# A change to a kernel

A Trainium2 kernel in Tile for eight cores. Each change is traced through the code before it is run; then its result is given, and at the end why.

## The inputs

From the reference program:

~~~python
D_MODEL = 1024
BATCH = 1
SEQ = 1024
DEPTH = 2
CHUNK = 64
HEAD_DIM = 64
A_Q_HEADS = 8
A_KV_HEADS = 2
A_WINDOW = 128
A_WINDOW_CHUNKS = A_WINDOW // CHUNK
B_HEADS = 8
SB_BLOCK = 128
C_HEADS = 16
C_LEFT_CHUNKS = 8
C_REL_CLIP = 256
C_REL_SIZE = (CHUNK - 1) + C_REL_CLIP + 1
T5_BUCKETS = 32
T5_MAX_DIST = 128
N_GROUPS = 4
EXPERTS_PER_GROUP = 8
N_EXPERTS = N_GROUPS * EXPERTS_PER_GROUP
D_EXPERT = 512
MOE_TOP_K = 2
MOE_BLOCK = 128
DEEPNORM_ALPHA = (2 * DEPTH) ** 0.25
DEEPNORM_BETA = (8 * DEPTH) ** -0.25
LN_EPS = 1e-5
NEG_INF = -1e30
N_EVEN = (DEPTH + 1) // 2
N_ODD = DEPTH // 2
A_Q_W = A_Q_HEADS * HEAD_DIM
A_KV_W = A_KV_HEADS * HEAD_DIM
B_W = B_HEADS * HEAD_DIM
AB_SPLIT_SIZES = (A_Q_W, A_KV_W, A_KV_W, B_W, B_W, B_W)
AB_IN = sum(AB_SPLIT_SIZES)
AB_OUT = A_Q_W + B_W
C_W = C_HEADS * HEAD_DIM
kernel_name = "hybrid_swa_stickbreak_chunkattn_hmoe"
_drawn_inputs = setup_float32
def setup_float32(seed: int = 0) -> dict:
    key = jax.random.key(0)
    ks = jax.random.split(key, 18)
    f32 = jnp.float32
    nrm = lambda k, shape, sc: jax.random.normal(k, shape, f32) * sc
    return {
        "x": nrm(ks[0], (BATCH, SEQ, D_MODEL), 1.0),
        "ab_w_in": nrm(ks[1], (N_EVEN, D_MODEL, AB_IN), D_MODEL ** -0.5),
        "ab_w_out": nrm(ks[2], (N_EVEN, AB_OUT, D_MODEL), AB_OUT ** -0.5 * DEEPNORM_BETA),
        "ab_sinks": nrm(ks[3], (N_EVEN, A_Q_HEADS), 0.5),
        "t5_bias": nrm(ks[4], (T5_BUCKETS, A_Q_HEADS), 0.5),
        "c_w_in": nrm(ks[5], (N_ODD, D_MODEL, 3 * C_W), D_MODEL ** -0.5),
        "c_w_out": nrm(ks[6], (N_ODD, C_W, D_MODEL), C_W ** -0.5 * DEEPNORM_BETA),
        "c_rel_bias": nrm(ks[7], (N_ODD, C_HEADS, C_REL_SIZE), 0.5),
        "ln_gain": 1.0 + nrm(ks[8], (DEPTH, 2, D_MODEL), 0.02),
        "ln_bias": nrm(ks[9], (DEPTH, 2, D_MODEL), 0.02),
        "moe_w_group": nrm(ks[10], (DEPTH, D_MODEL, N_GROUPS), D_MODEL ** -0.5),
        "moe_b_group": nrm(ks[11], (DEPTH, N_GROUPS), 0.01),
        "moe_w_router": nrm(ks[12], (DEPTH, N_GROUPS, D_MODEL, EXPERTS_PER_GROUP), D_MODEL ** -0.5),
        "moe_b_router": nrm(ks[13], (DEPTH, N_GROUPS, EXPERTS_PER_GROUP), 0.01),
        "moe_w_gate": nrm(ks[14], (DEPTH, N_EXPERTS, D_MODEL, D_EXPERT), D_MODEL ** -0.5),
        "moe_w_up": nrm(ks[15], (DEPTH, N_EXPERTS, D_MODEL, D_EXPERT), D_MODEL ** -0.5),
        "moe_w_down": nrm(ks[16], (DEPTH, N_EXPERTS, D_EXPERT, D_MODEL), D_EXPERT ** -0.5 * DEEPNORM_BETA),
    }
def setup_float32(seed=0):
    import zlib
    import numpy as np
    out = dict(_drawn_inputs(seed))
    spreads = {}
    factors = {'ab_sinks': 25.416,
     'c_rel_bias': 2.957,
     'moe_b_group': 17.033,
     'moe_b_router': 7.258,
     't5_bias': 2.956}
    for name, (base, spread) in spreads.items():
        noise = np.random.default_rng([zlib.crc32(name.encode()), seed]).standard_normal(out[name].shape)
        drawn = base * np.exp(spread * noise) if base else spread * noise
        out[name] = jnp.asarray(drawn.astype(out[name].dtype))
    for name, factor in factors.items():
        out[name] = (out[name] * factor).astype(out[name].dtype)
    return out
def setup_inputs():
    return {k: jnp.asarray(v).astype(jnp.bfloat16) for k, v in setup_float32(0).items()}
~~~

## The kernel

This version passes the check below. Parts that the changes do not touch are left out, as marked.

~~~python
import numpy as np
import ml_dtypes
import concourse.bass as bass
import concourse.tile as tile
from concourse import mybir
from concourse.kernels.custom_comms.mesh import (
    tile_mesh_allgather_device,
    tile_mesh_alltoall_device,
    tile_mesh_einops_device,
)
ACT = mybir.ActivationFunctionType
ALU = mybir.AluOpType
AX = mybir.AxisListType
BF = mybir.dt.bfloat16
F32 = mybir.dt.float32
F16 = mybir.dt.float16
U32 = mybir.dt.uint32
RG = [list(range(8))]
NEG = -1e30
ALPHA = float((2 * 2) ** 0.25)
EPS = 1e-5
IA = 1.0 / ALPHA
C = 24
NE = 4
M = NE * C
def input_shard_spec():
    every = ("core_a", "core_b", "hbm")
    return {
        "moe_w_gate": (None, every, None, None),
        "moe_w_up": (None, every, None, None),
        "moe_w_down": (None, every, None, None),
    }
def _t5_bucket(rel):
    nb, max_exact = 16, 8
    ret = np.where(rel > 0, nb, 0)
    n = np.abs(rel)
    nf = np.maximum(n, 1).astype(np.float32)
    large = max_exact + (
        np.log(nf / np.float32(max_exact)) / np.float32(np.log(128 / max_exact)) * np.float32(nb - max_exact)
    ).astype(np.int32)
    large = np.minimum(large, nb - 1)
    return ret + np.where(n < max_exact, n, large)
def _constants():
    p = np.arange(128)
    ident = np.eye(128)
    tri = -(p[:, None] >= p[None, :]).astype(np.float32)
    nones = -np.ones((128, 128))
    upper = (p[:, None] < p[None, :]).astype(np.float32)
    anti = (p[:, None] + p[None, :] == 127).astype(np.float32)
    onehot = np.zeros((128, 384))
    r = np.arange(383)
    onehot[_t5_bucket(r - 255), r] = 1.0
    return np.concatenate([ident, tri, nones, upper, anti, onehot], axis=1).astype(ml_dtypes.bfloat16)
def kernel(tc, ins, outs):
    nc = tc.nc
    pid = nc.partition_id()
    x_in, out = ins["x"], outs[0]
    ctx = []
    def enter(guard):
        obj = guard.__enter__()
        ctx.append(guard)
        return obj
    const = enter(tc.sbuf_pool(name="const", bufs=1))
    wpool = enter(tc.sbuf_pool(name="wpool", bufs=2))
    pools = [wpool, wpool]
    keep = enter(tc.sbuf_pool(name="keep", bufs=1))
    psum = enter(tc.psum_pool(name="psum", bufs=4))
    def pbank(shape, dtype=F32, name="pbank"):
        return psum.tile(shape, dtype, name=name, tag="b1", bufs=2)
    def pbig(shape, dtype=F32, name="pbig"):
        return psum.tile(shape, dtype, name=name, tag="big", bufs=3)
    def after(inst, *others):
        for o in others:
            tc.add_manual_dep(
                inst.ins,
                o.ins.name,
                mybir.DependencyInfo(mybir.DependencyClass.Sync, mybir.DependencyReason.DATA),
                reason="bulk loads behind the small ones",
            )
    def act_set(name, pin=True):
        ins_ = nc.scalar.preload_act_table_set(name)
        if pin:
            tc.keep_in_program_order(ins_)
        return ins_
    act_set("softplus")
    flip = [0]
    fence = []
    def evac(dst, src, scale=None):
        flip[0] ^= 1
        if flip[0]:
            if scale is None:
                nc.vector.tensor_copy(dst, src)
            else:
                nc.vector.tensor_scalar_mul(dst, src, scale)
        elif scale is None:
            nc.scalar.copy(dst, src)
        else:
            nc.scalar.mul(dst, src, scale)
    cst = const.tile([128, 1024], BF, name="cst")
    nc.sync.dma_start(out=cst[:], in_=nc.inline_tensor(_constants(), name="cst_table")[:, :])
    ident, tri, nones, upper, anti = (cst[:, i * 128 : (i + 1) * 128] for i in range(5))
    oh5 = cst[0:32, 640 : 640 + 383]
    dram = enter(tc.tile_pool(name="dram", bufs=1, space=bass.MemoryType.DRAM))
    ph0 = tc.sbuf_pool(name="ph0", bufs=1)
    p0 = ph0.__enter__()
    wo = p0.tile([128, 8, 1024], BF, name="wo")
    qkvt = [p0.tile([128, 1024], BF, name=n) for n in ("qT", "kT")] + [p0.tile([128, 8, 128], BF, name="v")]
    yT = p0.tile([128, 1024], BF, name="yT")
    outer0 = p0
    ph0a = tc.sbuf_pool(name="ph0a", bufs=1)
    p0 = ph0a.__enter__()
    xT = p0.tile([128, 8, 1024], BF, name="xT")
    wqk = p0.tile([128, 8, 384], BF, name="wqk")
    ph0x = tc.sbuf_pool(name="ph0x", bufs=1)
    p0 = ph0x.__enter__()
    xin = p0.tile([128, 8, 1024], BF, name="xin")
    w_ab = ins["ab_w_in"][0].rearrange("(t p) n -> p t n", p=128)
    kvh = pid // 4
    def load_x(lo, hi):
        for t in range(lo, hi):
            nc.sync.dma_start(out=xin[:, t, :], in_=x_in[0, t * 128 : (t + 1) * 128, :])
    def load_wab(*cols):
        for dst, src in cols:
            nc.sync.dma_start(out=wqk[:, :, dst : dst + 64], in_=w_ab[:, :, bass.ds(src, 64)])
# ... lines 125 to 128 left out
    xown = const.tile([128, 1024], BF, name="xown")
    nc.sync.dma_start(out=xown[:], in_=x_in[0, bass.ds(pid * 128, 128), :])
    sink = const.tile([128, 1], BF, name="sink")
    nc.gpsimd.dma_start(out=sink[:], in_=ins["ab_sinks"][0:1, bass.ds(pid, 1)].partition_broadcast(128))
    t5c = const.tile([32, 1], BF, name="t5c")
    nc.gpsimd.dma_start(out=t5c[:], in_=ins["t5_bias"][:, bass.ds(pid, 1)])
    rel = const.tile([128, 2, 3], BF, name="rel")
    for h in range(2):
        for kt in range(3):
# ... lines 138 to 142 left out
    wr = const.tile([128, 2, 8, 40], BF, name="wr")
    rb = const.tile([1, 2, 40], BF, name="rb")
    ones1 = const.tile([1, 128], BF, name="ones1")
# ... lines 146 to 157 left out
    w1 = const.tile([128, 8, 384], BF, name="w1")
    w_c = ins["c_w_in"][0].rearrange("(t p) n -> p t n", p=128)
    nhalf = const.tile([128, 1], F32, name="nhalf")
    nc.vector.memset(nhalf[:], -0.5)
    iota = const.tile([128, 8 * M], F16, name="iota")
    nc.gpsimd.iota(iota[:], pattern=[[1, 8 * M]], base=0, channel_multiplier=0, allow_small_or_imprecise_dtypes=True)
    lnt = {}
    def load_ln(l, *behind):
        for nm in ("ln_gain", "ln_bias"):
            lnt[nm] = keep.tile([128, 2, 1024], BF, name=nm)
            dma = nc.sync.dma_start(
                out=lnt[nm][:].rearrange("p k n -> p (k n)"),
                in_=ins[nm][l : l + 1].rearrange("o k n -> o (k n)").partition_broadcast(128),
            )
            after(dma, *behind)
    load_ln(0)
    def load_weights(l, experts, *behind):
        tiles = []
        for e in experts:
            g = pools[e // 2].tile([128, 8, 512], BF, name="wg", tag="wg")
            u = pools[e // 2].tile([128, 8, 512], BF, name="wu", tag="wu")
            d = pools[e // 2].tile([128, 4, 1024], BF, name="wd", tag="wd")
            for dst, nm in ((g, "moe_w_gate"), (u, "moe_w_up"), (d, "moe_w_down")):
                dma = nc.sync.dma_start(out=dst[:], in_=ins[nm][l, e].rearrange("(t p) f -> p t f", p=128))
                after(dma, *behind)
            tiles.append((g, u, d))
        return tiles
    def toeplitz(name, vec, width, n):
        buf = dram.tile([128, width], BF, name=name + "_d")
        nc.gpsimd.dma_start(out=buf[:], in_=vec)
        res = const.tile([128, n], BF, name=name)
        b = buf[:]
        src = bass.AP(b.tensor, b.offset + 127, [[width - 1, 128], [1, n]])
        fence.append(nc.gpsimd.dma_start(out=res[:], in_=src))
        return res
    qdone = [None]
    def project_qk(tiles, w, h, rhs_of, which=(0, 1)):
        for i, dst in [(k, tiles[k]) for k in which]:
            ps = pbank([128, 512])
            for d in range(8):
                nc.tensor.matmul(
                    ps[:], lhsT=w[:, d, i * 128 : (i + 1) * 128], rhs=rhs_of(d, h), start=d == 0, stop=d == 7
                )
            if i == 0:
                qdone[0] = nc.scalar.mul(dst[:, h * 512 : (h + 1) * 512], ps[:], 0.125)
            else:
                nc.vector.tensor_copy(dst[:, h * 512 : (h + 1) * 512], ps[:])
    def project_v(tiles, w, lhs_of):
        for t2 in range(2):
            ps = pbank([128, 4, 128])
            for t in range(4):
                for d in range(8):
                    nc.tensor.matmul(
                        ps[:, t, :], lhsT=lhs_of(d, t2 * 4 + t), rhs=w[:, d, 256:384], start=d == 0, stop=d == 7
                    )
            evac(tiles[2][:, t2 * 4 : t2 * 4 + 4, :], ps[:])
    def transpose_x(t2):
        pt = pbig([128, 2, 8, 128], BF, name="pt")
        for t in range(2):
            for d in range(8):
                nc.tensor.transpose(pt[:, t, d, :], xin[:, 2 * t2 + t, d * 128 : (d + 1) * 128], ident)
        for t in range(2):
            o = (2 * t2 + t) * 128
            evac(xT[:, :, o : o + 128], pt[:, t])
    biasC = []
    def bias_tables():
        t5b = const.tile([32, 128], BF, name="t5b")
        nc.vector.tensor_copy(t5b[:], t5c[:].to_broadcast([32, 128]))
        pv = pbank([128, 383])
        nc.tensor.matmul(pv[:], lhsT=t5b[:], rhs=oh5, start=True, stop=True)
        vec5 = p0.tile([128, 383], BF, name="vec5")
        nc.vector.tensor_copy(vec5[:], pv[:])
        biasA = toeplitz("biasA", vec5[:], 383, 256)
        nc.gpsimd.memset(biasA[0:64, 0:64], NEG)
        nc.gpsimd.memset(biasA[0:64, 192:256], NEG)
        nc.gpsimd.memset(biasA[64:128, 0:128], NEG)
        negt = const.tile([128, 128], BF, name="negt")
        nc.vector.memset(negt[:], NEG)
        for h in range(2):
            vecc = p0.tile([128, 767], BF, name=f"vecc{h}")
            pv2 = pbank([128, 320])
            for kt in range(3):
                n = 128 if kt < 2 else 64
                relb = p0.tile([128, 128], BF, name=f"relb{h}{kt}")
                nc.vector.tensor_copy(relb[0:n, :], rel[0:n, h, kt : kt + 1].to_broadcast([n, 128]))
                r0 = 702 - 128 * kt - (n - 1) - 383
                nc.tensor.matmul(
                    pv2[:, r0 : r0 + n], lhsT=relb[0:n, :], rhs=anti[0:n, 128 - n : 128], start=True, stop=True
                )
            nc.vector.tensor_copy(vecc[:, 383:703], pv2[:])
            nc.vector.tensor_copy(vecc[:, 0:383], vecc[:, 383:384].to_broadcast([128, 383]))
            nc.vector.memset(vecc[:, 703:767], 0.0)
            bc = toeplitz(f"biasC{h}", vecc[:], 767, 640)
            nc.gpsimd.memset(bc[0:64, 576:640], NEG)
            nc.gpsimd.memset(bc[64:128, 0:64], NEG)
            biasC.append(bc)
        return biasA, negt
    x_cols = lambda d, h: xT[:, d, h * 512 : (h + 1) * 512]
    with tc.manual_schedule(engines={mybir.EngineType.PE, mybir.EngineType.DVE, mybir.EngineType.Activation}):
        transpose_x(0)
        transpose_x(1)
        project_qk(qkvt, wqk, 0, x_cols)
        transpose_x(2)
        transpose_x(3)
        project_qk(qkvt, wqk, 1, x_cols, (0,))
        biasA, negt = bias_tables()
        project_qk(qkvt, wqk, 1, x_cols, (1,))
    qT, kT, v = qkvt
    for k in range(2):
        dma = nc.sync.dma_start(
            out=wo[64 * k : 64 * k + 64, :, :],
            in_=ins["ab_w_out"][0, 512 * k : 512 * k + 512, :].rearrange("(r p) n -> p r n", p=64),
        )
        after(dma, *fence)
    weights = load_weights(0, (0, 1), *fence)
    ph0x.__exit__(None, None, None)
    ph0b = tc.sbuf_pool(name="ph0b", bufs=1)
    p0 = ph0b.__enter__()
    def scores_b(kb):
        W = 1024 - 128 * kb
        z = pbig([128, 1024], name="z")
        pieces = [(a, min(512, W - a)) for a in range(0, W, 512)]
        for a, n in pieces:
            nc.tensor.matmul(
                z[:, a : a + n],
                lhsT=kT[64:128, kb * 128 : (kb + 1) * 128],
                rhs=qT[64:128, kb * 128 + a : kb * 128 + a + n],
                start=True,
                stop=False,
                skip_group_check=True,
            )
        return W, z, pieces
    sp = [None] * 8
    tails = [None] * 8
    wB = [None] * 8
    def b_softplus(kb):
        W, z, pieces = scores_b(kb)
        s = p0.tile([128, W], BF, name=f"sp{kb}")
        nc.scalar.activation(s[:], z[:, 0:W], ACT.Softplus)
        nc.gpsimd.tensor_tensor(s[:, 0:128], s[:, 0:128], upper, op=ALU.mult)
        sp[kb] = s
        if kb < 7:
            tail = p0.tile([128, W - 128], BF, name=f"tail{kb}")
            if kb < 6:
                nc.vector.tensor_add(tail[:, 128:], sp[kb + 1][:, 128:], tails[kb + 1][:])
            nc.vector.tensor_copy(tail[:, 0:128], sp[kb + 1][:, 0:128])
            tails[kb] = tail
    def b_weights(kb):
        W, z, pieces = scores_b(kb)
        for a, n in pieces:
            nc.tensor.matmul(
                z[:, a : a + n], lhsT=tri, rhs=sp[kb][:, a : a + n], start=False, stop=kb == 7, skip_group_check=True
            )
        for a, n in pieces:
            lo = max(a, 128)
            if lo < a + n:
                nc.tensor.matmul(
                    z[:, lo : a + n],
                    lhsT=nones,
                    rhs=tails[kb][:, lo - 128 : a + n - 128],
                    start=False,
                    stop=True,
                    skip_group_check=True,
                )
        w = p0.tile([128, W], BF, name=f"wB{kb}")
        nc.scalar.activation(w[:], z[:, 0:W], ACT.Exp)
        nc.vector.tensor_tensor(w[:, 0:128], w[:, 0:128], upper, op=ALU.mult)
        wB[kb] = w
    pob = []
    zero = const.tile([128, 64], BF, name="zero")
    nc.vector.memset(zero[:], 0.0)
    def b_values_start():
        for h in range(2):
            pob.append(pbank([128, 512], name=f"pob{h}"))
            nc.tensor.matmul(
                pob[h][64:128, :], lhsT=zero[:], rhs=cst[:, 0:512], start=True, stop=False, skip_group_check=True
            )
    def b_values(kb):
        base = kb * 128
        for h in range(2):
            lo, hi = max(base, h * 512), (h + 1) * 512
            if lo < hi:
                nc.tensor.matmul(
                    pob[h][64:128, lo - h * 512 : 512],
                    lhsT=v[:, kb, 64:128],
                    rhs=wB[kb][:, lo - base : hi - base],
                    start=False,
                    stop=kb == 0,
                    skip_group_check=True,
                )
    vps = []
    def v_tile(t):
        if t % 4 == 0:
            vps.append(pbank([128, 4, 128], name="vps"))
        for d in range(8):
            nc.tensor.matmul(
                vps[-1][:, t % 4, :],
                lhsT=xT[:, d, t * 128 : (t + 1) * 128],
                rhs=wqk[:, d, 256:384],
                start=d == 0,
                stop=d == 7,
            )
        if t % 4 == 3:
            nc.vector.tensor_copy(v[:, t - 3 : t + 1, :], vps[-1][:])
    sinkf = const.tile([128, 1], F32, name="sinkf")
    nc.vector.tensor_copy(sinkf[:], sink[:])
    mx = p0.tile([128, 8], F32, name="mx")
    nmx = p0.tile([128, 8], F32, name="nmx")
    sums = p0.tile([128, 8], F32, name="sums")
    esk = p0.tile([128, 8], F32, name="esk")
    pA = p0.tile([128, 8, 256], BF, name="pA")
    def a_scores(i2):
        ps = pbank([128, 2, 256], name="psA")
        for j in range(2):
            i = 2 * i2 + j
            q = qT[0:64, i * 128 : (i + 1) * 128]
            if i == 0:
                nc.tensor.matmul(ps[:, j, 0:128], lhsT=ident, rhs=negt[:], start=True, stop=True)
                lo = 128
            else:
                lo = 0
            nc.tensor.matmul(
                ps[:, j, lo:256],
                lhsT=q,
                rhs=kT[0:64, (i - 1) * 128 + lo : (i + 1) * 128],
                start=True,
                stop=False,
            )
            nc.tensor.matmul(ps[:, j, lo:256], lhsT=ident, rhs=biasA[:, lo:256], start=False, stop=True)
        s2 = slice(2 * i2, 2 * i2 + 2)
        nc.vector.reduce_max(out=mx[:, s2], in_=ps[:], axis=AX.X)
        nc.vector.tensor_scalar(nmx[:, s2], mx[:, s2], sinkf[:], -1.0, op0=ALU.max, op1=ALU.mult)
        for j in range(2):
            i = 2 * i2 + j
            nc.scalar.activation(
                pA[:, i, :], ps[:, j, :], ACT.Exp, bias=nmx[:, i : i + 1], scale=1.0, accum_out=sums[:, i : i + 1]
            )
        nc.scalar.activation(esk[:, s2], nmx[:, s2], ACT.Exp, bias=sinkf[:], scale=1.0)
        nc.vector.tensor_add(sums[:, s2], sums[:, s2], esk[:, s2])
        nc.vector.reciprocal(sums[:, s2], sums[:, s2])
        for j in range(2):
            i = 2 * i2 + j
            nc.vector.tensor_scalar_mul(pA[:, i, :], pA[:, i, :], sums[:, i : i + 1])
    def a_transpose(i4):
        pt = pbank([128, 4, 2, 128], BF, name="ptA")
        for j in range(4):
            i = 4 * i4 + j
            for k in range(2):
                nc.tensor.transpose(pt[:, j, k, :], pA[:, i, k * 128 : (k + 1) * 128], ident)
        ptS = p0.tile([128, 4, 2, 128], BF, name="ptS", tag="ptS", bufs=2)
        nc.vector.tensor_copy(ptS[:], pt[:])
        return ptS
    def a_values(i4, ptS):
        po = pbank([128, 512], name="poA")
        for j in range(4):
            i = 4 * i4 + j
            dst = po[0:64, j * 128 : (j + 1) * 128]
            if i > 0:
                nc.tensor.matmul(dst, lhsT=v[:, i - 1, 0:64], rhs=ptS[:, j, 0, :], start=True, stop=False)
            nc.tensor.matmul(dst, lhsT=v[:, i, 0:64], rhs=ptS[:, j, 1, :], start=i == 0, stop=True)
        nc.vector.tensor_scalar_mul(yT[0:64, i4 * 512 : (i4 + 1) * 512], po[0:64, :], IA)
    with tc.manual_schedule(engines={mybir.EngineType.PE, mybir.EngineType.Activation}):
        for kb in (7, 6, 5):
            b_softplus(kb)
        v_tile(0)
        b_softplus(4)
        v_tile(1)
        b_softplus(3)
        v_tile(2)
        b_softplus(2)
        v_tile(3)
        b_softplus(1)
        v_tile(4)
        v_tile(5)
        b_softplus(0)
        v_tile(6)
        v_tile(7)
        act_set("exp_and_others", False)
        a_scores(0)
        a_scores(1)
        b_weights(7)
        b_weights(6)
        a_scores(2)
        b_weights(5)
        a_scores(3)
        pt0 = a_transpose(0)
        b_weights(4)
        a_values(0, pt0)
        b_weights(3)
        pt1 = a_transpose(1)
        b_weights(2)
        a_values(1, pt1)
        b_values_start()
        for kb in (7, 6, 5, 4, 3):
            b_values(kb)
        b_weights(1)
        b_values(2)
        b_weights(0)
        b_values(1)
        b_values(0)
        nc.vector.tensor_scalar_mul(yT[64:128, 0:512], pob[0][64:128, :], IA)
        nc.scalar.mul(yT[64:128, 512:1024], pob[1][64:128, :], IA)
    projected = [None]
    def a2a_and_project(y, wo_tile, resid):
        yR = keep.tile([128, 8, 128], BF, name="yR")
        tile_mesh_alltoall_device(
            tc, yR[:], y[:].rearrange("p (s f) -> p s f", s=8), replica_groups=RG
        )
        mix = []
        for h in range(2):
            m = pbank([128, 512], name="mix")
            cols = slice(h * 512, (h + 1) * 512)
            nc.tensor.matmul(m[:], lhsT=ident, rhs=resid[:, cols], start=True, stop=False)
            for r in range(8):
                mm = nc.tensor.matmul(m[:], lhsT=yR[:, r, :], rhs=wo_tile[:, r, cols], start=False, stop=r == 7)
                projected[0] = mm
            mix.append(m)
        return mix
    def layer_norm(mix, li):
        gain, shift = lnt["ln_gain"][:, li % 2, :], lnt["ln_bias"][:, li % 2, :]
        stats = keep.tile([128, 2, 6], F32, name="ln_st")
        for h in range(2):
            nc.vector.bn_stats(stats[:, h, :], mix[h][:])
        mv = keep.tile([128, 2], F32, name="ln_mv")
        nc.vector.bn_aggr(mv[:], stats[:])
        rstd = keep.tile([128, 1], F32, name="ln_rs")
        nc.vector.tensor_scalar_add(rstd[:], mv[:, 1:2], EPS / (ALPHA * ALPHA))
        nc.gpsimd.tensor_tensor(rstd[:], rstd[:], nhalf[:], op=ALU.pow)
        tmp = keep.tile([128, 1024], F32, name="ln_t")
        yb = keep.tile([128, 1024], BF, name="ln_b", bufs=2)
        for h in range(2):
            c = slice(h * 512, (h + 1) * 512)
            nc.vector.scalar_tensor_tensor(
                tmp[:, c], mix[h][:], mv[:, 0:1], gain[:, c], op0=ALU.subtract, op1=ALU.mult
            )
        for h in range(2):
            c = slice(h * 512, (h + 1) * 512)
            nc.vector.scalar_tensor_tensor(yb[:, c], tmp[:, c], rstd[:], shift[:, c], op0=ALU.mult, op1=ALU.add)
        return yb
    def transpose_tokens(pool, yb, name):
        yt = pool.tile([128, 8, 128], BF, name=name)
        for h in range(2):
            pt = pbank([128, 4, 128], BF, name="ptT")
            for d in range(4):
                o = (4 * h + d) * 128
                nc.tensor.transpose(pt[:, d, :], yb[:, o : o + 128], ident)
            if h == 0:
                nc.scalar.copy(yt[:, 0:4, :], pt[:])
            else:
                nc.vector.tensor_copy(yt[:, 4:8, :], pt[:])
        return yt
    iota8k = const.tile([128, 32], F32, name="iota8k")
    nc.vector.tensor_scalar(iota8k[:], iota[:, 0:32], float(C), None, op0=ALU.mult)
    def moe(pool, l, xb, wts):
# ... lines 512 to 516 left out
        g8 = pool.tile([128, 8], F32, name="g8")
        nc.vector.max(g8[:], pl[:, 0:8])
        g4 = pool.tile([128, 4], F32, name="g4")
        nc.scalar.copy(g4[:], pl[:, 0:4])
        pen = pool.tile([128, 4], F32, name="pen")
        nc.vector.tensor_scalar(pen[:], pl[:, 0:4], g8[:, 0:1], NEG, op0=ALU.is_lt, op1=ALU.mult)
        em = pool.tile([128, 4, 8], F32, name="em")
# ... lines 524 to 527 left out
        t8 = pool.tile([128, 8], F32, name="t8")
        ti = pool.tile([128, 8], U32, name="ti")
        nc.vector.max(t8[:], emf)
        E = pool.tile([128, 32], BF, name="E")
# ... lines 532 to 535 left out
        idx = pool.tile([128, 2], F32, name="idx")
        nc.vector.tensor_copy(idx[:], ti[:, 0:2])
        V = pool.tile([128, 32], F32, name="V")
        V2 = pool.tile([128, 32], F32, name="V2")
# ... lines 540 to 542 left out
        slot = pool.tile([128, 2], F32, name="slot")
        junk = pool.tile([128, 2, 32], F32, name="junk")
# ... lines 545 to 549 left out
        P = pool.tile([128, 8 * M], BF, name="P")
        P2 = pool.tile([128, 8 * M], BF, name="P2")
        nc.vector.tensor_scalar(P[:], iota[:], slot[:, 0:1], None, op0=ALU.is_equal)
        nc.vector.tensor_scalar(P2[:], iota[:], slot[:, 1:2], None, op0=ALU.is_equal)
        Ps = pool.tile([128, 8 * M], BF, name="Ps")
        nc.vector.tensor_add(Ps[:], P[:], P2[:])
        xs = pool.tile([128, 8, 8, M], BF, name="xs")
# ... lines 557 to 563 left out
        xr = pool.tile([128, 8, 8 * M], BF, name="xr")
        tile_mesh_alltoall_device(tc, xr[:], xs[:].rearrange("p s d m -> p s (d m)"), replica_groups=RG)
        xr4 = xr[:].rearrange("p s (d e c) -> p d e s c", d=8, e=NE)
        ngm = pool.tile([128, 2], F32, name="ngm")
        nc.vector.tensor_scalar_mul(ngm[:, 0:1], g8[:, 0:1], -1.0)
        nc.vector.tensor_scalar_mul(ngm[:, 1:2], t8[:, 0:1], -1.0)
        gs = pool.tile([128, 1], F32, name="gs")
        ge = pool.tile([128, 4], F32, name="ge")
        nc.scalar.activation(ge[:], g4[:], ACT.Exp, bias=ngm[:, 0:1], scale=1.0, accum_out=gs[:])
        e1 = pool.tile([128, 1], F32, name="e1")
        nc.scalar.activation(e1[:], t8[:, 1:2], ACT.Exp, bias=ngm[:, 1:2], scale=1.0)
        act_set("silu_and_others")
        wts2 = pool.tile([128, 2], F32, name="wts2")
        den = pool.tile([128, 1], F32, name="den")
# ... lines 578 to 581 left out
        Pw = pool.tile([128, 8 * M], BF, name="Pw")
# ... lines 583 to 585 left out
        PT = pool.tile([M, 8, 128], BF, name="PT")
        pt = pbank([128, 8, 128], BF, name="ptP")
# ... lines 588 to 590 left out
        rec = pool.tile([M, 8, 1024], BF, name="rec")
        for e in range(NE):
            g, u, dn = wts[e]
            hT = pool.tile([128, 4, 8 * C], BF, name="hT", tag="hT", bufs=2)
            for m2 in range(2):
# ... lines 596 to 616 left out
                sg = pool.tile([128, 2, 8, C], BF, name="sg", tag="sg", bufs=2)
# ... lines 618 to 625 left out
            for lo, n in ((0, 16), (16, 8)):
# ... lines 627 to 637 left out
                ob = pool.tile([rows, 1024], BF, name=f"ob{lo}", tag=f"ob{lo}", bufs=2)
# ... lines 639 to 650 left out
        for h in range(2):
            m = pbank([128, 512], name="mix")
            cols = slice(h * 512, (h + 1) * 512)
            nc.tensor.matmul(m[:], lhsT=ident, rhs=xb[:, cols], start=True, stop=False)
            for s in range(8):
                nc.tensor.matmul(m[:], lhsT=PT[:, s, :], rhs=rec[:, s, cols], start=False, stop=s == 7)
            mix.append(m)
        return mix
    acc = a2a_and_project(yT, wo, xown)
    ph0b.__exit__(None, None, None)
    ph0a.__exit__(None, None, None)
    ph0.__exit__(None, None, None)
    pools[1] = enter(tc.sbuf_pool(name="wpool2", bufs=2))
    weights.extend(load_weights(0, (2,), projected[0]))
    x1b = layer_norm(acc, 0)
    with tc.sbuf_pool(name="moe0", bufs=1) as mp:
        acc = moe(mp, 0, x1b, weights)
    x2b = layer_norm(acc, 1)
    with tc.sbuf_pool(name="ph1", bufs=1) as p1:
        x2T = transpose_tokens(p1, x2b, "x2T")
        xall = p1.tile([128, 8, 8, 128], BF, name="xall")
        gather = tile_mesh_allgather_device(
# ... lines 673 to 678 left out
        tiles1 = [p1.tile([128, 1024], BF, name=n) for n in ("qT1", "kT1")] + [p1.tile([128, 8, 128], BF, name="v1")]
        cols1 = lambda d, h: xall[:, 4 * h : 4 * h + 4, d, :]
        project_qk(tiles1, w1, 0, cols1)
        project_qk(tiles1, w1, 1, cols1)
        project_v(tiles1, w1, lambda d, t: xall[:, t, d, :])
        qT, kT, v = tiles1
        wo1 = p1.tile([128, 8, 1024], BF, name="wo1")
        dma = nc.sync.dma_start(out=wo1[:], in_=ins["c_w_out"][0].rearrange("(r p) n -> p r n", p=128))
        after(dma, qdone[0])
        load_ln(1, qdone[0])
        weights = load_weights(1, (0, 1), qdone[0])
        yT1 = p1.tile([128, 1024], BF, name="yT1")
        ytok = p1.tile([128, 8, 128], BF, name="ytok")
        units = [(i, h) for i in range(8) for h in range(2)]
        state = {}
        def c_scores(n):
            i, h = units[n]
            nk = min(i, 4) + 1
            W, k0, t0 = 128 * nk, 128 * (5 - nk), i - nk + 1
            hs = slice(64 * h, 64 * h + 64)
            ps = pbig([128, 1024])
            for a in range(0, W, 512):
                w = min(512, W - a)
                nc.tensor.matmul(
                    ps[:, a : a + w],
                    lhsT=qT[hs, i * 128 : (i + 1) * 128],
                    rhs=kT[hs, t0 * 128 + a : t0 * 128 + a + w],
                    start=True,
                    stop=False,
                )
                nc.tensor.matmul(
                    ps[:, a : a + w], lhsT=ident, rhs=biasC[h][:, k0 + a : k0 + a + w], start=False, stop=True
                )
            nm = p1.tile([128, 1], F32, name="nm", tag="nm", bufs=4)
            sm = p1.tile([128, 1], F32, name="sm", tag="sm", bufs=6)
            nc.vector.reduce_max(out=nm[:], in_=ps[:, 0:W], axis=AX.X, negate=True)
            pb = p1.tile([128, 640], BF, name="pb", tag="pb", bufs=5)
            nc.scalar.activation(pb[:, 0:W], ps[:, 0:W], ACT.Exp, bias=nm[:], scale=1.0, accum_out=sm[:])
            state[n] = (pb, sm)
        def c_transpose(n):
            i, h = units[n]
            nk = min(i, 4) + 1
            pb, sm = state[n]
            nc.vector.reciprocal(sm[:], sm[:])
            bank = pbank([128, 512], name="ptC")
            pt = bank[:, 0:320].bitcast(BF).rearrange("p (k q) -> p k q", k=5)
            for k in range(nk):
                nc.tensor.transpose(pt[:, k, :], pb[:, k * 128 : (k + 1) * 128], ident)
            pts = p1.tile([128, 5, 128], BF, name="pts", tag="pts", bufs=4)
            evac(pts[:, 0:nk, :], pt[:, 0:nk, :])
            state[n] = (pts, sm, bank)
        def c_values(n):
            i, h = units[n]
            nk = min(i, 4) + 1
            hs = slice(64 * h, 64 * h + 64)
            pts, sm, bank = state.pop(n)
            po = bank[:, 320:384]
            for k in range(nk):
                nc.tensor.matmul(
                    po, lhsT=pts[:, k, :], rhs=v[:, i - nk + 1 + k, hs], start=k == 0, stop=k == nk - 1
                )
            nc.vector.tensor_scalar(ytok[:, i, hs], po, sm[:], IA, op0=ALU.mult, op1=ALU.mult)
            if i % 4 == 3 and h == 1:
                pt = pbank([128, 4, 128], BF, name="ptY")
                for j in range(4):
                    nc.tensor.transpose(pt[:, j, :], ytok[:, i - 3 + j, :], ident)
                evac(yT1[:, (i - 3) * 128 : (i + 1) * 128], pt[:].rearrange("p j t -> p (j t)"))
        with tc.manual_schedule(engines={mybir.EngineType.PE}):
            for n in range(16 + 4):
                if 0 <= n - 4 < 16:
                    c_values(n - 4)
                if 0 <= n - 3 < 16:
                    c_transpose(n - 3)
                if n < 16:
                    c_scores(n)
        acc = a2a_and_project(yT1, wo1, x2b)
        weights.extend(load_weights(1, (2,), projected[0]))
    x3b = layer_norm(acc, 2)
    with tc.sbuf_pool(name="moe1", bufs=1) as mp:
        acc = moe(mp, 1, x3b, weights)
    x4b = layer_norm(acc, 3)
    with tc.sbuf_pool(name="fin", bufs=1) as fp:
        fin = fp.tile([128, 8, 1024], BF, name="fin")
        tile_mesh_allgather_device(tc, fin[:], x4b[:], "R p f -> S p R f", replica_groups=RG)
        for r in range(8):
            nc.sync.dma_start(out=out[0, r * 128 : (r + 1) * 128, :], in_=fin[:, r, :])
    for guard in reversed(ctx):
        guard.__exit__(None, None, None)
~~~

## The check

Each version is built for the chip and then run in the instruction-level simulator with its race detector on. The run must end, and the outputs must be finite and agree with the reference within bounds. A version can fail by a data race, a semaphore race, a deadlock, NaN or inf, wrong values, a read of memory that it has not written, or a refusal by the build. The simulator fills memory that was never written with NaN and refuses most reads of bytes that still belong to an earlier tile. Tile gives a tile its slot at its first write; tiles of one tag take their slots in the order in which the code first writes them, while other ready work may be reordered; a deadlock over slots is found when the kernel is built.

## Change 1, to the kernel above

~~~diff
--- before.py
+++ after.py
@@ -64,11 +64,18 @@
     wpool = enter(tc.sbuf_pool(name="wpool", bufs=2))
     pools = [wpool, wpool]
     keep = enter(tc.sbuf_pool(name="keep", bufs=1))
-    psum = enter(tc.psum_pool(name="psum", bufs=4))
+    psum1 = enter(tc.psum_pool(name="psum1", bufs=2))
+    wide = [None]
+    def open_wide(name):
+        wide[0] = tc.psum_pool(name=name, bufs=1)
+        return wide[0].__enter__()
+    def close_wide():
+        wide[0].__exit__(None, None, None)
+    psum = [open_wide("wide0")]
     def pbank(shape, dtype=F32, name="pbank"):
-        return psum.tile(shape, dtype, name=name, tag="b1", bufs=2)
+        return psum1.tile(shape, dtype, name=name, tag="b1", bufs=2)
     def pbig(shape, dtype=F32, name="pbig"):
-        return psum.tile(shape, dtype, name=name, tag="big", bufs=3)
+        return psum[0].tile(shape, dtype, name=name, tag="big", bufs=3)
     def after(inst, *others):
         for o in others:
             tc.add_manual_dep(
@@ -184,11 +191,11 @@
         return tiles
     def toeplitz(name, vec, width, n):
         buf = dram.tile([128, width], BF, name=name + "_d")
-        nc.gpsimd.dma_start(out=buf[:], in_=vec)
+        nc.sync.dma_start(out=buf[:], in_=vec)
         res = const.tile([128, n], BF, name=name)
         b = buf[:]
         src = bass.AP(b.tensor, b.offset + 127, [[width - 1, 128], [1, n]])
-        fence.append(nc.gpsimd.dma_start(out=res[:], in_=src))
+        fence.append(nc.sync.dma_start(out=res[:], in_=src))
         return res
     qdone = [None]
     def project_qk(tiles, w, h, rhs_of, which=(0, 1)):
@@ -219,8 +226,7 @@
         for t in range(2):
             o = (2 * t2 + t) * 128
             evac(xT[:, :, o : o + 128], pt[:, t])
-    biasC = []
-    def bias_tables():
+    def bias_a():
         t5b = const.tile([32, 128], BF, name="t5b")
         nc.vector.tensor_copy(t5b[:], t5c[:].to_broadcast([32, 128]))
         pv = pbank([128, 383])
@@ -233,12 +239,15 @@
         nc.gpsimd.memset(biasA[64:128, 0:128], NEG)
         negt = const.tile([128, 128], BF, name="negt")
         nc.vector.memset(negt[:], NEG)
+        return biasA, negt
+    biasC = []
+    def bias_c():
         for h in range(2):
-            vecc = p0.tile([128, 767], BF, name=f"vecc{h}")
+            vecc = keep.tile([128, 767], BF, name=f"vecc{h}")
             pv2 = pbank([128, 320])
             for kt in range(3):
                 n = 128 if kt < 2 else 64
-                relb = p0.tile([128, 128], BF, name=f"relb{h}{kt}")
+                relb = keep.tile([128, 128], BF, name=f"relb{h}{kt}")
                 nc.vector.tensor_copy(relb[0:n, :], rel[0:n, h, kt : kt + 1].to_broadcast([n, 128]))
                 r0 = 702 - 128 * kt - (n - 1) - 383
                 nc.tensor.matmul(
@@ -251,17 +260,33 @@
             nc.gpsimd.memset(bc[0:64, 576:640], NEG)
             nc.gpsimd.memset(bc[64:128, 0:64], NEG)
             biasC.append(bc)
-        return biasA, negt
     x_cols = lambda d, h: xT[:, d, h * 512 : (h + 1) * 512]
+    v = qkvt[2]
+    vps = []
+    def v_tile(t):
+        if t % 4 == 0:
+            vps.append(pbank([128, 4, 128], name="vps"))
+        for d in range(8):
+            nc.tensor.matmul(
+                vps[-1][:, t % 4, :],
+                lhsT=xT[:, d, t * 128 : (t + 1) * 128],
+                rhs=wqk[:, d, 256:384],
+                start=d == 0,
+                stop=d == 7,
+            )
+        if t % 4 == 3:
+            nc.vector.tensor_copy(v[:, t - 3 : t + 1, :], vps[-1][:])
     with tc.manual_schedule(engines={mybir.EngineType.PE, mybir.EngineType.DVE, mybir.EngineType.Activation}):
         transpose_x(0)
         transpose_x(1)
-        project_qk(qkvt, wqk, 0, x_cols)
+        project_qk(qkvt, wqk, 0, x_cols, (0,))
         transpose_x(2)
+        project_qk(qkvt, wqk, 0, x_cols, (1,))
         transpose_x(3)
-        project_qk(qkvt, wqk, 1, x_cols, (0,))
-        biasA, negt = bias_tables()
-        project_qk(qkvt, wqk, 1, x_cols, (1,))
+        for t in range(4):
+            v_tile(t)
+        biasA, negt = bias_a()
+        project_qk(qkvt, wqk, 1, x_cols)
     qT, kT, v = qkvt
     for k in range(2):
         dma = nc.sync.dma_start(
@@ -273,11 +298,14 @@
     ph0x.__exit__(None, None, None)
     ph0b = tc.sbuf_pool(name="ph0b", bufs=1)
     p0 = ph0b.__enter__()
-    def scores_b(kb):
+    def scores_b(kb, between=()):
         W = 1024 - 128 * kb
         z = pbig([128, 1024], name="z")
         pieces = [(a, min(512, W - a)) for a in range(0, W, 512)]
+        between = list(between)
         for a, n in pieces:
+            if between:
+                between.pop(0)()
             nc.tensor.matmul(
                 z[:, a : a + n],
                 lhsT=kT[64:128, kb * 128 : (kb + 1) * 128],
@@ -286,6 +314,8 @@
                 stop=False,
                 skip_group_check=True,
             )
+        for f in between:
+            f()
         return W, z, pieces
     sp = [None] * 8
     tails = [None] * 8
@@ -302,8 +332,13 @@
                 nc.vector.tensor_add(tail[:, 128:], sp[kb + 1][:, 128:], tails[kb + 1][:])
             nc.vector.tensor_copy(tail[:, 0:128], sp[kb + 1][:, 0:128])
             tails[kb] = tail
-    def b_weights(kb):
-        W, z, pieces = scores_b(kb)
+    def b_weights(kb, i2=None):
+        if i2 is None:
+            W, z, pieces = scores_b(kb)
+        else:
+            ps = pbank([128, 2, 256], name="psA")
+            W, z, pieces = scores_b(kb, [lambda j=j: a_scores(ps, 2 * i2 + j, j) for j in range(2)])
+            a_softmax(ps, i2)
         for a, n in pieces:
             nc.tensor.matmul(
                 z[:, a : a + n], lhsT=tri, rhs=sp[kb][:, a : a + n], start=False, stop=kb == 7, skip_group_check=True
@@ -345,20 +380,6 @@
                     stop=kb == 0,
                     skip_group_check=True,
                 )
-    vps = []
-    def v_tile(t):
-        if t % 4 == 0:
-            vps.append(pbank([128, 4, 128], name="vps"))
-        for d in range(8):
-            nc.tensor.matmul(
-                vps[-1][:, t % 4, :],
-                lhsT=xT[:, d, t * 128 : (t + 1) * 128],
-                rhs=wqk[:, d, 256:384],
-                start=d == 0,
-                stop=d == 7,
-            )
-        if t % 4 == 3:
-            nc.vector.tensor_copy(v[:, t - 3 : t + 1, :], vps[-1][:])
     sinkf = const.tile([128, 1], F32, name="sinkf")
     nc.vector.tensor_copy(sinkf[:], sink[:])
     mx = p0.tile([128, 8], F32, name="mx")
@@ -366,24 +387,25 @@
     sums = p0.tile([128, 8], F32, name="sums")
     esk = p0.tile([128, 8], F32, name="esk")
     pA = p0.tile([128, 8, 256], BF, name="pA")
-    def a_scores(i2):
-        ps = pbank([128, 2, 256], name="psA")
+    def a_scores(ps, i, j):
+        lo = 0 if i else 128
+        nc.tensor.matmul(
+            ps[:, j, lo:256],
+            lhsT=qT[0:64, i * 128 : (i + 1) * 128],
+            rhs=kT[0:64, (i - 1) * 128 + lo : (i + 1) * 128],
+            start=True,
+            stop=False,
+            skip_group_check=True,
+        )
+    def a_softmax(ps, i2):
         for j in range(2):
             i = 2 * i2 + j
-            q = qT[0:64, i * 128 : (i + 1) * 128]
             if i == 0:
-                nc.tensor.matmul(ps[:, j, 0:128], lhsT=ident, rhs=negt[:], start=True, stop=True)
-                lo = 128
-            else:
-                lo = 0
+                nc.tensor.matmul(ps[:, j, 0:128], lhsT=ident, rhs=negt[:], start=True, stop=True, skip_group_check=True)
+            lo = 0 if i else 128
             nc.tensor.matmul(
-                ps[:, j, lo:256],
-                lhsT=q,
-                rhs=kT[0:64, (i - 1) * 128 + lo : (i + 1) * 128],
-                start=True,
-                stop=False,
-            )
-            nc.tensor.matmul(ps[:, j, lo:256], lhsT=ident, rhs=biasA[:, lo:256], start=False, stop=True)
+                ps[:, j, lo:256], lhsT=ident, rhs=biasA[:, lo:256], start=False, stop=True, skip_group_check=True
+            )
         s2 = slice(2 * i2, 2 * i2 + 2)
         nc.vector.reduce_max(out=mx[:, s2], in_=ps[:], axis=AX.X)
         nc.vector.tensor_scalar(nmx[:, s2], mx[:, s2], sinkf[:], -1.0, op0=ALU.max, op1=ALU.mult)
@@ -417,33 +439,24 @@
             nc.tensor.matmul(dst, lhsT=v[:, i, 0:64], rhs=ptS[:, j, 1, :], start=i == 0, stop=True)
         nc.vector.tensor_scalar_mul(yT[0:64, i4 * 512 : (i4 + 1) * 512], po[0:64, :], IA)
     with tc.manual_schedule(engines={mybir.EngineType.PE, mybir.EngineType.Activation}):
-        for kb in (7, 6, 5):
+        for kb in (7, 6, 5, 4):
             b_softplus(kb)
-        v_tile(0)
-        b_softplus(4)
-        v_tile(1)
+        v_tile(4)
         b_softplus(3)
-        v_tile(2)
+        v_tile(5)
         b_softplus(2)
-        v_tile(3)
+        v_tile(6)
         b_softplus(1)
-        v_tile(4)
-        v_tile(5)
+        v_tile(7)
         b_softplus(0)
-        v_tile(6)
-        v_tile(7)
         act_set("exp_and_others", False)
-        a_scores(0)
-        a_scores(1)
-        b_weights(7)
-        b_weights(6)
-        a_scores(2)
-        b_weights(5)
-        a_scores(3)
+        b_weights(7, 0)
+        b_weights(6, 1)
+        b_weights(5, 2)
+        b_weights(4, 3)
         pt0 = a_transpose(0)
-        b_weights(4)
+        b_weights(3)
         a_values(0, pt0)
-        b_weights(3)
         pt1 = a_transpose(1)
         b_weights(2)
         a_values(1, pt1)
@@ -657,6 +670,7 @@
             mix.append(m)
         return mix
     acc = a2a_and_project(yT, wo, xown)
+    bias_c()
     ph0b.__exit__(None, None, None)
     ph0a.__exit__(None, None, None)
     ph0.__exit__(None, None, None)
@@ -689,68 +703,93 @@
         weights = load_weights(1, (0, 1), qdone[0])
         yT1 = p1.tile([128, 1024], BF, name="yT1")
         ytok = p1.tile([128, 8, 128], BF, name="ytok")
-        units = [(i, h) for i in range(8) for h in range(2)]
         state = {}
-        def c_scores(n):
-            i, h = units[n]
+        def c_scores(i):
             nk = min(i, 4) + 1
             W, k0, t0 = 128 * nk, 128 * (5 - nk), i - nk + 1
-            hs = slice(64 * h, 64 * h + 64)
-            ps = pbig([128, 1024])
-            for a in range(0, W, 512):
-                w = min(512, W - a)
-                nc.tensor.matmul(
-                    ps[:, a : a + w],
-                    lhsT=qT[hs, i * 128 : (i + 1) * 128],
-                    rhs=kT[hs, t0 * 128 + a : t0 * 128 + a + w],
-                    start=True,
-                    stop=False,
+            ps = psum[0].tile([128, 1280], F32, name="psC", tag="pair", bufs=2)
+            cuts = [[(a, min(W, b)) for a, b in ((0, 512), (512, 640)) if a < W],
+                    [(a, min(W, b)) for a, b in ((0, 384), (384, 640)) if a < W]]
+            for c in range(2):
+                for h in range(2):
+                    if c < len(cuts[h]):
+                        a, b = cuts[h][c]
+                        hs = slice(64 * h, 64 * h + 64)
+                        nc.tensor.matmul(
+                            ps[:, 640 * h + a : 640 * h + b],
+                            lhsT=qT[hs, i * 128 : (i + 1) * 128],
+                            rhs=kT[hs, t0 * 128 + a : t0 * 128 + b],
+                            start=True,
+                            stop=False,
+                            skip_group_check=True,
+                        )
+            for h in range(2):
+                for a, b in cuts[h]:
+                    nc.tensor.matmul(
+                        ps[:, 640 * h + a : 640 * h + b],
+                        lhsT=ident,
+                        rhs=biasC[h][:, k0 + a : k0 + b],
+                        start=False,
+                        stop=True,
+                        skip_group_check=True,
+                    )
+            nm = p1.tile([128, 2], F32, name="nm", tag="nm", bufs=4)
+            sm = p1.tile([128, 2], F32, name="sm", tag="sm", bufs=4)
+            pbs = []
+            for h in range(2):
+                sl = slice(640 * h, 640 * h + W)
+                nc.vector.reduce_max(out=nm[:, h : h + 1], in_=ps[:, sl], axis=AX.X, negate=True)
+                pb = p1.tile([128, 640], BF, name="pb", tag="pb", bufs=6)
+                nc.scalar.activation(
+                    pb[:, 0:W], ps[:, sl], ACT.Exp, bias=nm[:, h : h + 1], scale=1.0, accum_out=sm[:, h : h + 1]
                 )
-                nc.tensor.matmul(
-                    ps[:, a : a + w], lhsT=ident, rhs=biasC[h][:, k0 + a : k0 + a + w], start=False, stop=True
-                )
-            nm = p1.tile([128, 1], F32, name="nm", tag="nm", bufs=4)
-            sm = p1.tile([128, 1], F32, name="sm", tag="sm", bufs=6)
-            nc.vector.reduce_max(out=nm[:], in_=ps[:, 0:W], axis=AX.X, negate=True)
-            pb = p1.tile([128, 640], BF, name="pb", tag="pb", bufs=5)
-            nc.scalar.activation(pb[:, 0:W], ps[:, 0:W], ACT.Exp, bias=nm[:], scale=1.0, accum_out=sm[:])
-            state[n] = (pb, sm)
-        def c_transpose(n):
-            i, h = units[n]
+                pbs.append(pb)
+            state[i] = (pbs, sm)
+        def c_transpose(i, h):
             nk = min(i, 4) + 1
-            pb, sm = state[n]
-            nc.vector.reciprocal(sm[:], sm[:])
+            pbs, sm = state[i]
+            if h == 0:
+                nc.vector.reciprocal(sm[:], sm[:])
             bank = pbank([128, 512], name="ptC")
             pt = bank[:, 0:320].bitcast(BF).rearrange("p (k q) -> p k q", k=5)
             for k in range(nk):
-                nc.tensor.transpose(pt[:, k, :], pb[:, k * 128 : (k + 1) * 128], ident)
+                nc.tensor.transpose(pt[:, k, :], pbs[h][:, k * 128 : (k + 1) * 128], ident)
             pts = p1.tile([128, 5, 128], BF, name="pts", tag="pts", bufs=4)
-            evac(pts[:, 0:nk, :], pt[:, 0:nk, :])
-            state[n] = (pts, sm, bank)
-        def c_values(n):
-            i, h = units[n]
+            if h == 0:
+                nc.vector.tensor_copy(pts[:, 0:nk, :], pt[:, 0:nk, :])
+            else:
+                nc.scalar.copy(pts[:, 0:nk, :], pt[:, 0:nk, :])
+            state[i, h] = (pts, bank)
+        def c_values(i, h):
             nk = min(i, 4) + 1
             hs = slice(64 * h, 64 * h + 64)
-            pts, sm, bank = state.pop(n)
+            pts, bank = state[i, h]
+            sm = state[i][1]
             po = bank[:, 320:384]
             for k in range(nk):
                 nc.tensor.matmul(
                     po, lhsT=pts[:, k, :], rhs=v[:, i - nk + 1 + k, hs], start=k == 0, stop=k == nk - 1
                 )
-            nc.vector.tensor_scalar(ytok[:, i, hs], po, sm[:], IA, op0=ALU.mult, op1=ALU.mult)
+            nc.vector.tensor_scalar(ytok[:, i, hs], po, sm[:, h : h + 1], IA, op0=ALU.mult, op1=ALU.mult)
             if i % 4 == 3 and h == 1:
                 pt = pbank([128, 4, 128], BF, name="ptY")
                 for j in range(4):
                     nc.tensor.transpose(pt[:, j, :], ytok[:, i - 3 + j, :], ident)
                 evac(yT1[:, (i - 3) * 128 : (i + 1) * 128], pt[:].rearrange("p j t -> p (j t)"))
+        close_wide()
+        psum[0] = open_wide("wide1")
         with tc.manual_schedule(engines={mybir.EngineType.PE}):
-            for n in range(16 + 4):
-                if 0 <= n - 4 < 16:
-                    c_values(n - 4)
-                if 0 <= n - 3 < 16:
-                    c_transpose(n - 3)
-                if n < 16:
-                    c_scores(n)
+            c_scores(0)
+            c_scores(1)
+            for i in range(8):
+                c_transpose(i, 0)
+                c_transpose(i, 1)
+                if i + 2 < 8:
+                    c_scores(i + 2)
+                c_values(i, 0)
+                c_values(i, 1)
+        close_wide()
+        psum[0] = open_wide("wide2")
         acc = a2a_and_project(yT1, wo1, x2b)
         weights.extend(load_weights(1, (2,), projected[0]))
     x3b = layer_norm(acc, 2)
@@ -762,5 +801,6 @@
         tile_mesh_allgather_device(tc, fin[:], x4b[:], "R p f -> S p R f", replica_groups=RG)
         for r in range(8):
             nc.sync.dma_start(out=out[0, r * 128 : (r + 1) * 128, :], in_=fin[:, r, :])
+    close_wide()
     for guard in reversed(ctx):
         guard.__exit__(None, None, None)
~~~

### Trace

1. The diff, hunk by hunk.
 - PSUM pools: `psum1` keeps tag `b1` (2 slots of one bank). Tag `big` moves to a reopenable pool `wide0/1/2`.
 - `toeplitz`: both DMAs move from gpsimd to sync.
 - `bias_tables` splits into `bias_a` and `bias_c`. `vecc` and `relb` move from `p0` to `keep`, and `bias_c` runs after the first all-to-all.
 - `v_tile` moves earlier. Four tiles run in the first schedule and four in the second.
 - `scores_b` takes `between`; `b_weights(kb, i2)` interleaves `a_scores` into it.
 - `a_scores` splits into `a_scores(ps, i, j)` and `a_softmax(ps, i2)`, with `skip_group_check=True`.
 - Layer 1 `c_scores(i)` handles both heads in one tile `[128, 1280]`, tag `pair`, 2 slots. `nm`, `sm`, `pb` and `state` are reshaped.
 - `close_wide`/`open_wide` surround the layer 1 schedule, and a last `close_wide` ends the kernel.

2. PSUM space. `big` holds up to 4096 bytes, so 2 banks, times 3 is 6; with `b1` that makes 8. In `wide1`, `pair` is 1280*4 = 5120 bytes, padded to 3 banks, times 2 is 6; with `b1`, 8 again. In `wide2`, 6 + 2 = 8. The count fits exactly. The uses of these pools inside `moe` are partly left out.

3. Do the moved bias tables still have writers before their readers? `biasC` is filled by `bias_c()`, before `ph1` opens and before `c_scores` reads it. `rel` and `anti` live in `const`. `vecc` columns 383:703 come from `pv2`, 0:383 from a broadcast of column 383, and 703:767 from a memset, so the DMA source is fully written. `keep` grows by about 2*1536 + 6*256 = 4608 bytes, while `p0` shrinks. `fence` now holds only the `biasA` read at the time it is used, which only loosens weight timing. The DRAM write and read are both accesses to `buf`, as the two calls name it, so Tile's dependency carries the wait to the sync queue; plain copies are legal on that queue.

4. Does `v_tile` leave a gap in `v`? Trips 0 to 3 write `vps[0]`, and t=3 copies `v[:, 0:4, :]`. Trip 4 appends a second bank and t=7 copies `v[:, 4:8, :]`. All eight are written before `a_values`. The tile `v` is `qkvt[2]`, the same object as before.

5. Slots in the layer 1 loop. At trip i, `c_transpose(i,0)` and `(i,1)` take both `b1` slots, and `c_values` frees them. At i=3, `ptY` needs one slot; bank (3,0) is free after its `tensor_scalar`, issued earlier. `pb` has 6 slots for pairs i, i+1 and i+2. `sm` has 4 with 3 live. `pair` needs tile i's exps done before `c_scores(i+2)`; those depend only on earlier matmuls. No cycle appears.

6. `a_scores` in `b_weights(7, 0)`: `ps` is `[128, 2, 256]` F32, 2048 bytes, exactly one bank. `pieces` for kb=7 is `[(0,128)]`. The PE order is: A score j=0 (i=0, columns 128:256, `start=True`), z piece, A score j=1 (i=1, columns 256:512, `start=True`). Then in `a_softmax`: `negt` into columns 0:128 with `start=True`, bias j=0 with `start=False`, bias j=1 with `start=False`.
 Is each score still marked as written when its bias arrives? The Trainium skill's PSUM page states that a matmul with the first flag clears the written bits of the whole 2 KiB bank on the quadrants it writes, and that a later matmul without it overwrites where the bit is clear. All outputs here span 128 partitions, hence all four quadrants.
 After score j=0, bits 128:256 are set. Score j=1 clears the bank and sets 256:512. `negt` clears again and sets 0:128. Bias j=0 finds 128:256 clear and overwrites the score; bias j=1 finds 256:512 clear and overwrites too. Both query tiles 0 and 1 lose their q·k term.

7. Middle and last trips. `b_weights(6, 1)` has i=2 and 3, no `negt`. Score j=1 clears the bits of j=0, so bias i=2 overwrites its score; bias i=3 adds correctly. For `b_weights(4, 3)`, W=512 gives one piece, and i=6 loses its score while i=7 keeps it. So tiles 0, 1, 2, 4 and 6 of each A head use softmax over bias alone. In the old code each j closed its group with the bias before the next `start=True`, so no bits were needed afterwards. `skip_group_check=True` changes no written bit on the matmul. The values stay finite.

8. Does the interleaving hurt `z`? The z pieces sit in their own two banks, one piece per bank, each with `start=True` once. `psA` is another bank. z survives.

9. `c_scores` banks. Head 0 uses columns 0:640, head 1 uses 640:1280. Bank edges are at 512 and 1024, so cuts (0,512),(512,640) and (0,384),(384,640) stay within single banks. For i=0, W=128: head 0 in bank 0, head 1 in bank 1, clean. For i=3, W=512: head 1's second piece is 1024:1152 in bank 2, clean.
 For i=4, W=640, the order is head 0 bank 0; head 1 columns 640:1024 bank 1; head 0 columns 512:640 bank 1 with `start=True`; head 1 bank 2. The third clears the bits of the second, so head 1's bias overwrites its first 384 key scores. This repeats for i=4..7.

10. The same pair raises a second question: head 1 contracts over partitions 64:128 and head 0 over 0:64, different row tiles, issued back to back into bank 1. The Trainium skill's PSUM page says different row tiles must not write one bank at the same time, and that software must order them. Only queue order stands between these two. This is a possible bank conflict from i=4 on; whether it shows depends on overlap and on what the race detector models.

11. Operands: DVE and Activation read PSUM in `reduce_max` and `activation` across up to 640 columns, one PSUM input each. The bitcast `ptC` bank is as shaped before. `po` starts a group in that bank after the transposes were evacuated into `pts`, which its matmul reads.

12. Weighing. The lost written bits in `a_softmax` hold on every schedule, start in layer 0, and are repeated in layer 1; they leave finite, clearly wrong attention weights. The row-tile conflict in bank 1 comes later and depends on overlap, so it ranks second. The forecast is wrong values, with the bank conflict as the main alternative.

Verdict before the run: it gives wrong values (chance of passing: 9 in 100).

### Result

The version failed with a data race.

~~~text
concourse.bass_interp.WorkerRaceCondition: Worker process crashed during simulation: 1 (exit code 1), 2 (exit code 1), 3 (exit code 1), 4 (exit code 1), 5 (exit code 1), 6 (exit code 1), 7 (exit code 1), 8 (exit code 1)
Worker 1 raised bass_rust.PsumBankConflict: PSUM bank conflict (core 0): PE WRITE(psC_1662) and the earlier PE WRITE(psC_1662) both use PSUM bank 3, partitions 0-31, and nothing orders them: the earlier instruction is PE instruction #1632 and engine PE is only synchronized with PE instructions through #1616. PSUM collision: two Tensor Engine matmuls from different row tiles (stationary operands at SBUF partitions 64 and 0, tiling mode 64x128) write the same PSUM bank quadrant (partitions 0-127 and 0-127) without ordering. The PE array runs different row tiles of one tiling mode concurrently; o [cut]
Prior Instruction I-1664 :  PE Matmult out=[dt.float32@psC_1662_set+640:[[1280, 128], [1, 384]]] in=[dt.bfloat16@kT1_1429_set+65536:[[1024, 64], [1, 384]], dt.bfloat16@qT1_1428_set+66048:[[1024, 64], [1, 128]]] start_tensor_calc=True stop_tensor_calc=False tile_size=(64, 128) tile_position=(64, 0) ldweights=False  layer=timed_kernel
Current Instruction I-1665 :  PE Matmult out=[dt.float32@psC_1662_set+512:[[1280, 128], [1, 128]]] in=[dt.bfloat16@kT1_1429_set+512:[[1024, 64], [1, 128]], dt.bfloat16@qT1_1428_set+512:[[1024, 64], [1, 128]]] start_tensor_calc=True stop_tensor_calc=False tile_size=(64, 128) tile_position=(0, 0) ldweights=False  layer=timed_kernel
Prior Instruction Traceback:
File "kernel.py", line 788, in kernel
c_scores(i + 2)
File "kernel.py", line 718, in c_scores
nc.tensor.matmul(
~~~

## Trying a fix

Step 10 found it: `psC_1662`, I-1664 (head 1, row 64, column 640) and I-1665 (head 0, row 0, column 512) share bank 3 at `c_scores(4)`; the message is cut. Each head needs its own banks, which also cures step 9. Steps 6 and 7 need each A group closed before the next start.

~~~diff
--- before.py
+++ after.py
@@ -338,5 +338,5 @@
         else:
             ps = pbank([128, 2, 256], name="psA")
-            W, z, pieces = scores_b(kb, [lambda j=j: a_scores(ps, 2 * i2 + j, j) for j in range(2)])
+            W, z, pieces = scores_b(kb, [lambda: a_scores(ps, 2 * i2, 0)])
             a_softmax(ps, i2)
         for a, n in pieces:
@@ -389,4 +389,6 @@
     pA = p0.tile([128, 8, 256], BF, name="pA")
     def a_scores(ps, i, j):
+        if i == 0:
+            nc.tensor.matmul(ps[:, j, 0:128], lhsT=ident, rhs=negt[:], start=True, stop=True, skip_group_check=True)
         lo = 0 if i else 128
         nc.tensor.matmul(
@@ -401,6 +403,6 @@
         for j in range(2):
             i = 2 * i2 + j
-            if i == 0:
-                nc.tensor.matmul(ps[:, j, 0:128], lhsT=ident, rhs=negt[:], start=True, stop=True, skip_group_check=True)
+            if j == 1:
+                a_scores(ps, i, j)
             lo = 0 if i else 128
             nc.tensor.matmul(
@@ -708,7 +710,7 @@
             nk = min(i, 4) + 1
             W, k0, t0 = 128 * nk, 128 * (5 - nk), i - nk + 1
-            ps = psum[0].tile([128, 1280], F32, name="psC", tag="pair", bufs=2)
+            ps = [pbig([128, 1024], name="psC") for h in range(2)]
             cuts = [[(a, min(W, b)) for a, b in ((0, 512), (512, 640)) if a < W],
-                    [(a, min(W, b)) for a, b in ((0, 384), (384, 640)) if a < W]]
+                    [(a, min(W, b)) for a, b in ((0, 512), (512, 640)) if a < W]]
             for c in range(2):
                 for h in range(2):
@@ -717,5 +719,5 @@
                         hs = slice(64 * h, 64 * h + 64)
                         nc.tensor.matmul(
-                            ps[:, 640 * h + a : 640 * h + b],
+                            ps[h][:, a:b],
                             lhsT=qT[hs, i * 128 : (i + 1) * 128],
                             rhs=kT[hs, t0 * 128 + a : t0 * 128 + b],
@@ -727,5 +729,5 @@
                 for a, b in cuts[h]:
                     nc.tensor.matmul(
-                        ps[:, 640 * h + a : 640 * h + b],
+                        ps[h][:, a:b],
                         lhsT=ident,
                         rhs=biasC[h][:, k0 + a : k0 + b],
@@ -738,9 +740,8 @@
             pbs = []
             for h in range(2):
-                sl = slice(640 * h, 640 * h + W)
-                nc.vector.reduce_max(out=nm[:, h : h + 1], in_=ps[:, sl], axis=AX.X, negate=True)
+                nc.vector.reduce_max(out=nm[:, h : h + 1], in_=ps[h][:, 0:W], axis=AX.X, negate=True)
                 pb = p1.tile([128, 640], BF, name="pb", tag="pb", bufs=6)
                 nc.scalar.activation(
-                    pb[:, 0:W], ps[:, sl], ACT.Exp, bias=nm[:, h : h + 1], scale=1.0, accum_out=sm[:, h : h + 1]
+                    pb[:, 0:W], ps[h][:, 0:W], ACT.Exp, bias=nm[:, h : h + 1], scale=1.0, accum_out=sm[:, h : h + 1]
                 )
                 pbs.append(pb)
~~~

The heads write separate two-bank tiles, so no bank holds both row tiles and each start precedes its own bias. Three slots take six banks, plus two for `b1`: eight, as before. `c_scores(1)` waits only for exps of `c_scores(0)`, so no slot cycle shows. In the A part the order becomes score, z, bias, score, bias. The remaining risk is a fault after layer 1 attention that the race hid. Chance of passing: 86 in 100.

The patched version passed the check.

The run confirms that separate `pbig` tiles end the conflict, and that the outputs agree with the reference; the patched version was not run on a chip. The patch cures the fault. With three slots taken in turn a bank still passes from one head to the other, so "no bank holds both row tiles" is true only of one tile's life: the first write of the new tile waits for the exp that read the old one, and that exp comes after the old matmuls. The patch gives up the shared `pair` tile: three one-head slots replace two two-head slots. In layer 0 the second A score now comes after a full-height bias matmul. No run tested the `a_softmax` hunks alone.

## Why change 1 failed

The message supplies the deciding rule: different row tiles of one tiling mode run concurrently, so queue order alone does not order their writes to one bank and quadrant. Before the change each `c_scores(n)` took one head and its own `pbig` tile, and a bank passed to the other head only when its slot was reused. A chip would be harmed: the Trainium skill's PSUM page measured error 1004 for such writes at four or more columns.

The trace in hindsight. Step 10 found the exact pair, bank and first trip. It then closed on "possible", with "whether it shows depends on overlap", although the page it cited leaves that ordering to software and only PE queue order stood there. Step 12 went wrong by repeating "depends on overlap" and by ranking by place in the kernel: layer 0 before layer 1. Wrong values are judged on the outputs, after the run; an unordered pair stops the run when the second write is reached, at i=4.

Steps 6, 7 and 9 hold by the PSUM page's clearing rule, but their wrong values were not run to an output. The patched version removes them: in layer 0 the bias of j=0 closes its group before `a_scores(ps, i, j)` starts j=1, and in layer 1 each score piece has a bank to itself until its bias has been added.

To carry over. When two heads on different 64-partition halves are packed into one PSUM tile, work out the bank of every matmul piece at the widest trip: two row tiles of one tiling mode in one bank and quadrant with only PE queue order between them is a race. It is met before wrong values are, since values are compared at the end.
